# A change to a kernel

A Trainium2 kernel in Tile for eight cores. Each change is traced through the code before it is run; then its result is given, and at the end why.

## The inputs

From the reference program:

~~~python
D_MODEL = 1024
BATCH = 1
SEQ = 512
DEPTH = 1
HEAD_DIM = 64
N_HEADS_FOX = 8
N_HEADS_DIL = 8
D_FOX = N_HEADS_FOX * HEAD_DIM
D_DIL = N_HEADS_DIL * HEAD_DIM
D_MIX = D_FOX + D_DIL
D_PROJ = 3 * D_FOX + 3 * D_DIL + N_HEADS_FOX
DIL_PATTERNS = ((128, 1), (512, 4), (2048, 16))
BLOCK = 128
ROPE_THETA = 10000.0
N_GROUPS = 4
EXPERTS_PER_GROUP = 8
N_EXPERTS = N_GROUPS * EXPERTS_PER_GROUP
TOP_K_INNER = 2
D_EXPERT = 512
EPS = 1e-6
NEG = -1e30
FORGET_BIAS_INIT = 3.0
kernel_name = "hymba_fox_dilated_hmoe_block"
_drawn_inputs = setup_float32
def setup_float32(seed: int = 0) -> dict:
    key = jax.random.key(0)
    ks = jax.random.split(key, 20)
    f32 = jnp.float32
    def nrm(k, shape, scale):
        return jax.random.normal(k, shape, f32) * scale
    def gain(k, shape):
        return 1.0 + 0.02 * jax.random.normal(k, shape, f32)
    return {
        "x": jax.random.normal(ks[0], (BATCH, SEQ, D_MODEL), f32),
        "norm_mix": gain(ks[1], (DEPTH, D_MODEL)),
        "w_in": nrm(ks[2], (DEPTH, D_MODEL, D_PROJ), D_MODEL ** -0.5),
        "b_forget": FORGET_BIAS_INIT + 0.1 * jax.random.normal(ks[3], (DEPTH, N_HEADS_FOX), f32),
        "q_norm_fox": gain(ks[4], (DEPTH, HEAD_DIM)),
        "k_norm_fox": gain(ks[5], (DEPTH, HEAD_DIM)),
        "q_norm_dil": gain(ks[6], (DEPTH, HEAD_DIM)),
        "k_norm_dil": gain(ks[7], (DEPTH, HEAD_DIM)),
        "out_norm_fox": gain(ks[8], (DEPTH, D_FOX)),
        "out_norm_dil": gain(ks[9], (DEPTH, D_DIL)),
        "w_out": nrm(ks[10], (DEPTH, D_MIX, D_MODEL), D_MIX ** -0.5),
        "norm_ffn": gain(ks[11], (DEPTH, D_MODEL)),
        "w_router_group": nrm(ks[12], (DEPTH, D_MODEL, N_GROUPS), D_MODEL ** -0.5),
        "b_router_group": nrm(ks[13], (DEPTH, N_GROUPS), 0.01),
        "w_router_expert": nrm(ks[14], (DEPTH, N_GROUPS, D_MODEL, EXPERTS_PER_GROUP), D_MODEL ** -0.5),
        "b_router_expert": nrm(ks[15], (DEPTH, N_GROUPS, EXPERTS_PER_GROUP), 0.01),
        "w_gate": nrm(ks[16], (DEPTH, N_EXPERTS, D_MODEL, D_EXPERT), D_MODEL ** -0.5),
        "w_up": nrm(ks[17], (DEPTH, N_EXPERTS, D_MODEL, D_EXPERT), D_MODEL ** -0.5),
        "w_down": nrm(ks[18], (DEPTH, N_EXPERTS, D_EXPERT, D_MODEL), D_EXPERT ** -0.5),
    }
def setup_float32(seed=0):
    import zlib
    import numpy as np
    out = dict(_drawn_inputs(seed))
    spreads = {}
    factors = {'q_norm_fox': 10.724,
     'k_norm_fox': 3.373,
     'q_norm_dil': 3.165,
     'k_norm_dil': 3.597,
     'out_norm_dil': 9.021,
     'b_router_group': 29.127,
     'b_router_expert': 25.109,
     'out_norm_fox': 7.506,
     'norm_ffn': 5.72}
    for name, (base, spread) in spreads.items():
        noise = np.random.default_rng([zlib.crc32(name.encode()), seed]).standard_normal(out[name].shape)
        drawn = base * np.exp(spread * noise) if base else spread * noise
        out[name] = __import__('jax').numpy.asarray(drawn.astype(out[name].dtype))
    for name, factor in factors.items():
        out[name] = (out[name] * factor).astype(out[name].dtype)
    return out
def setup_inputs():
    return {k: jnp.asarray(v).astype(jnp.bfloat16) for k, v in setup_float32(0).items()}
~~~

## The kernel

This version passes the check below.

~~~python
import numpy as np
import ml_dtypes
import concourse.bass as bass
import concourse.tile as tile
from concourse import mybir
F32 = mybir.dt.float32
BF16 = mybir.dt.bfloat16
FP16 = mybir.dt.float16
I32 = mybir.dt.int32
ALU = mybir.AluOpType
ACTF = mybir.ActivationFunctionType
AX = mybir.AxisListType
EPS = 1e-6
CAP = 64
ENG = mybir.EngineType
GROUPS = [list(range(8))]
def input_shard_spec():
    ax = ("core_a", "core_b", "hbm")
    return {
        "w_gate": (None, ax, None, None),
        "w_up": (None, ax, None, None),
        "w_down": (None, ax, None, None),
        "b_forget": (None, ax),
    }
def _tables():
    p = np.arange(128)[:, None]
    c = np.arange(128)[None, :]
    neg = np.float32(-1e30)
    def block(delta):
        d = delta * 128 + p - c
        m = ((d >= 0) & (d <= 128)).astype(np.float64) + ((d >= 0) & (d % 4 == 0)) + ((d >= 0) & (d % 16 == 0))
        return np.where(m > 0, np.log(np.maximum(m, 1)), neg).astype(np.float32)
    bd = np.concatenate([block(3), block(2), block(1), block(0)], axis=1)
    inv_freq = (1.0 / (np.float32(10000.0) ** (np.arange(0, 64, 2, dtype=np.float32) / np.float32(64)))).astype(np.float32)
    ang = (np.arange(512, dtype=np.float32)[:, None] * inv_freq[None, :]).astype(np.float32)
    cos = np.cos(ang.astype(np.float64)).astype(np.float32)
    sin = np.sin(ang.astype(np.float64)).astype(np.float32)
    cosf = np.concatenate([cos, cos], axis=1)
    sinf = np.concatenate([-sin, sin], axis=1)
    rope = np.stack([cosf, sinf], axis=1).reshape(4, 128, 2, 64).transpose(1, 0, 2, 3).reshape(128, 512)
    ident = np.eye(128, dtype=np.float32)
    tri = (p <= c).astype(np.float32)
    pair = ((p % 64) == (c % 64)).astype(np.float32) / 1024.0
    f32 = np.concatenate([ident, pair, tri, bd], axis=1)
    iota = np.broadcast_to(np.arange(1, CAP + 1, dtype=np.float32)[None], (128, CAP))
    cmask = np.where(c <= p, 0.0, neg)
    b16 = np.concatenate([ident, (p < c).astype(np.float32), np.ones((128, 128), np.float32), iota, cmask], axis=1)
    return np.ascontiguousarray(f32), np.ascontiguousarray(rope), b16.astype(ml_dtypes.bfloat16)
def kernel(tc, ins, outs):
    nc = tc.nc
    out = outs[0]
    f32_np, rope_np, b16_np = _tables()
    f32_dram = nc.inline_tensor(f32_np, "tabf")
    rope_dram = nc.inline_tensor(rope_np, "tabr")
    b16_dram = nc.inline_tensor(b16_np, "tabb")
    def ts(o, i, s1, op0, s2=None, op1=ALU.bypass, eng=None, **kw):
        return (eng or nc.vector).tensor_scalar(out=o, in0=i, scalar1=s1, scalar2=s2, op0=op0, op1=op1, **kw)
    def tt(o, a, b, op, eng=None):
        return (eng or nc.vector).tensor_tensor(out=o, in0=a, in1=b, op=op)
    def stt(o, a, s, b, op0, op1, **kw):
        return nc.vector.scalar_tensor_tensor(out=o, in0=a, scalar=s, in1=b, op0=op0, op1=op1, **kw)
    def act(o, i, f, **kw):
        return nc.scalar.activation(out=o, in_=i, func=f, **kw)
    def zipped(*lists):
        n = max(len(x) for x in lists)
        for i in range(n):
            for x in lists:
                for f in x[i * len(x) // n:(i + 1) * len(x) // n]:
                    f()
    with (
        tc.sbuf_pool(name="const", bufs=1) as cst,
        tc.sbuf_pool(name="wts", bufs=1) as wts,
        tc.sbuf_pool(name="work", bufs=1) as wk,
        tc.psum_pool(name="ps", bufs=2) as pp,
        tc.manual_schedule(engines={ENG.PE, ENG.Activation, ENG.DVE, ENG.Pool, ENG.SP}),
    ):
        def psum(tag, dt=F32, cols=512):
            return pp.tile([128, cols], dt, tag=tag, name="ps_" + tag)
        def rsqrt(dst, src, scale, eps, n, np_=128, tag=""):
            m = wk.tile([128, n], F32, name="rs_m" + tag)[:np_]
            y = wk.tile([128, n], F32, name="rs_y" + tag)[:np_]
            a = wk.tile([128, n], F32, name="rs_a" + tag)[:np_]
            return [
                lambda: ts(m, src, scale, ALU.mult, eps, ALU.add),
                lambda: ts(y.bitcast(I32), m.bitcast(I32), -0.5, ALU.mult, float(0x5F1FFFF9), ALU.add),
                lambda: tt(a, y, y, ALU.mult),
                lambda: stt(a, a, -0.703952253, m, ALU.mult, ALU.mult),
                lambda: stt(y, a, 0.703952253 * 2.38924456, y, ALU.add, ALU.mult),
                lambda: tt(a, y, y, ALU.mult),
                lambda: stt(a, a, -0.5, m, ALU.mult, ALU.mult),
                lambda: stt(dst, a, 1.5, y, ALU.add, ALU.mult),
            ]
        pid_v = nc.vector.partition_id()
        early = tc.sbuf_pool(name="early", bufs=1)
        ep = early.__enter__()
        x_sb = ep.tile([128, 4, 1024], BF16, name="x_sb")
        xv = ins["x"][0]
        for t in range(4):
            (nc.sync if t > 1 else nc.scalar).dma_start(out=x_sb[:, t, :], in_=xv[t * 128:(t + 1) * 128, :])
        pid_s = nc.sync.partition_id()
        warm = cst.tile([128, 1], F32, name="warm")
        nc.vector.memset(warm[:], 0.0)
        lf = wk.tile([128, 8], F32, name="lf")
        nc.vector.memset(lf[:, 4:5], 0.0)
        act(warm[:], warm[:], ACTF.Exp)
        w_sb = ep.tile([128, 8, 385], BF16, name="w_sb")
        wv = ins["w_in"][0]
        for g in range(2):
            src = wv[:, g * 1536:(g + 1) * 1536].rearrange("(p k) (j h c) -> p k j h c", p=128, j=3, h=8)
            dst = w_sb[:, :, 0:384].rearrange("p k (j g c) -> p k j g c", j=3, g=2)
            for j in range(3):
                nc.sync.dma_start(out=dst[:, :, j, g, :], in_=src[:, :, j, bass.ds(pid_s, 1), :].rearrange("p k h c -> p k (h c)"))
        nc.sync.dma_start(out=w_sb[:, :, 384:385], in_=wv[:, 3072:3080].rearrange("(p k) h -> p k h", p=128)[:, :, bass.ds(pid_s, 1)])
        tabb = cst.tile([128, b16_np.shape[1]], BF16, name="tabb_sb")
        nc.gpsimd.dma_start(out=tabb[:], in_=b16_dram[:, :])
        gmix = cst.tile([128, 8], BF16, name="gmix")
        nc.gpsimd.dma_start(out=gmix[:], in_=ins["norm_mix"][0].rearrange("(p k) -> p k", p=128))
        gqk = cst.tile([128, 4, 64], BF16, name="gqk")
        for i, n in enumerate(["q_norm_fox", "q_norm_dil", "k_norm_fox", "k_norm_dil"]):
            nc.gpsimd.dma_start(out=gqk[:, i, :], in_=ins[n][0].partition_broadcast(128))
        bfor = cst.tile([128, 1], BF16, name="bfor")
        nc.gpsimd.dma_start(out=bfor[:], in_=ins["b_forget"][0].partition_broadcast(128))
        rope_t = cst.tile([128, 512], F32, name="rope_t")
        nc.sync.dma_start(out=rope_t[:], in_=rope_dram[:, :])
        tabf = cst.tile([128, f32_np.shape[1]], F32, name="tabf_sb")
        nc.sync.dma_start(out=tabf[:], in_=f32_dram[:, :])
        wo = wts.tile([128, 8, 1024], BF16, name="wo")
        wov = ins["w_out"][0]
        nc.sync.dma_start(out=wo[0:64], in_=wov[0:512, :].rearrange("(r p) d -> p r d", p=64))
        nc.sync.dma_start(out=wo[64:128], in_=wov[512:1024, :].rearrange("(r p) d -> p r d", p=64))
        xr = cst.tile([128, 512], BF16, name="xr")
        xt = xv.rearrange("(t s p) d -> s t p d", t=4, s=8)
        for hf in range(2):
            for t in range(4):
                nc.sync.dma_start(
                    out=xr[hf * 64 + t * 16:hf * 64 + (t + 1) * 16, :],
                    in_=xt[bass.ds(pid_s, 1), t, :, hf * 512:(hf + 1) * 512].rearrange("s p d -> (s p) d"),
                )
        ones_f = cst.tile([128, 128], F32, name="ones_f")
        nc.gpsimd.memset(ones_f[:], 1.0)
        ident_h = cst.tile([128, 128], FP16, name="ident_h")
        nc.gpsimd.tensor_copy(ident_h[:], tabb[:, 0:128])
        gqk_f = cst.tile([128, 4, 64], F32, name="gqk_f")
        ts(gqk_f[:, 0:2, :], gqk[:, 0:2, :], 0.125, ALU.mult, eng=nc.gpsimd)
        nc.gpsimd.tensor_copy(gqk_f[:, 2:4, :], gqk[:, 2:4, :])
        bfor_f = cst.tile([128, 1], F32, name="bfor_f")
        nc.gpsimd.tensor_copy(bfor_f[:], bfor[:])
        gout = cst.tile([128, 8], BF16, name="gout")
        nc.gpsimd.dma_start(out=gout[0:64, :], in_=ins["out_norm_fox"][0].rearrange("(r p) -> p r", p=64))
        nc.gpsimd.dma_start(out=gout[64:128, :], in_=ins["out_norm_dil"][0].rearrange("(r p) -> p r", p=64))
        gffn = cst.tile([128, 512], BF16, name="gffn")
        for hf in range(2):
            nc.gpsimd.dma_start(out=gffn[hf * 64:(hf + 1) * 64, :], in_=ins["norm_ffn"][0][hf * 512:(hf + 1) * 512].partition_broadcast(64))
        gfr = cst.tile([128, 8], BF16, name="gfr")
        nc.gpsimd.dma_start(out=gfr[:].rearrange("p (q b) -> p q b", q=4), in_=ins["norm_ffn"][0].rearrange("(q p b) -> p q b", q=4, p=128))
        wr = cst.tile([128, 5, 4, 16], BF16, name="wr")
        nc.gpsimd.dma_start(out=wr[:, 4, :, 0:8], in_=ins["w_router_group"][0].rearrange("(q p b) g -> p q (b g)", q=4, p=128))
        for g in range(4):
            nc.gpsimd.dma_start(out=wr[:, g], in_=ins["w_router_expert"][0][g].rearrange("(q p b) e -> p q (b e)", q=4, p=128))
        br = cst.tile([64, 36], BF16, name="br")
        nc.gpsimd.dma_start(out=br[:, 0:4], in_=ins["b_router_group"][0].partition_broadcast(64))
        nc.gpsimd.dma_start(out=br[:, 4:36], in_=ins["b_router_expert"][0].rearrange("g e -> (g e)").partition_broadcast(64))
        wg, wu, wd = [], [], []
        LOADS = []
        for e in range(4):
            g_ = wts.tile([128, 8, 512], BF16, name=f"wg{e}")
            u_ = wts.tile([128, 8, 512], BF16, name=f"wu{e}")
            d_ = wts.tile([128, 4, 1024], BF16, name=f"wd{e}")
            LOADS.append((g_, ins["w_gate"][0][e]))
            LOADS.append((u_, ins["w_up"][0][e]))
            LOADS.append((d_, ins["w_down"][0][e]))
            wg.append(g_)
            wu.append(u_)
            wd.append(d_)
        def load_weights(lo, hi, hold=False):
            for i in range(lo, hi):
                w_, src = LOADS[i]
                if hold and i == lo:
                    nc.vector.memset(w_[0:1, 0, 0:1], 0.0)
                nc.sync.dma_start(out=w_[:], in_=src.rearrange("(k p) f -> p k f", p=128))
        load_weights(0, 5)
        ident = tabf[:, 0:128]
        pair_f = tabf[:, 128:256]
        tri_f = tabf[:, 256:384]
        bias_d = tabf[:, 384:896]
        rope = rope_t[:].rearrange("p (t s c) -> p t s c", t=4, s=2)
        ident_b = tabb[:, 0:128]
        tri_b = tabb[:, 128:256]
        ones_b = tabb[:, 256:384]
        iota_b = tabb[:, 384:384 + CAP]
        cmask_b = tabb[:, 384 + CAP:512 + CAP]
        gout_f = cst.tile([128, 8], F32, name="gout_f")
        nc.gpsimd.tensor_copy(gout_f[:], gout[:])
        gfr_f = cst.tile([128, 8], F32, name="gfr_f")
        nc.gpsimd.tensor_copy(gfr_f[:], gfr[:])
        wr_f = cst.tile([128, 8, 36], F32, name="wr_f")
        wrv = wr_f[:].rearrange("p (q b) z -> p q b z", q=4)
        gfv = gfr_f[:].rearrange("p (q b) -> p q b", q=4).unsqueeze(3)
        tt(wrv[:, :, :, 0:4], wr[:, 4, :, 0:8].rearrange("p q (b g) -> p q b g", b=2), gfv.to_broadcast([128, 4, 2, 4]), ALU.mult, nc.gpsimd)
        for g in range(4):
            tt(wrv[:, :, :, 4 + g * 8:12 + g * 8], wr[:, g].rearrange("p q (b e) -> p q b e", b=2), gfv.to_broadcast([128, 4, 2, 8]), ALU.mult, nc.gpsimd)
        br_f = cst.tile([64, 36], F32, name="br_f")
        nc.gpsimd.tensor_copy(br_f[:], br[:])
        ssx = wk.tile([128, 4], F32, name="ssx")
        junk = wk.tile([128, 1024], BF16, name="junk")
        junk2 = wk.tile([128, 1024], BF16, name="junk2")
        gmix_f = cst.tile([128, 8], F32, name="gmix_f")
        def ssx_dve(t):
            nc.vector.tensor_tensor_reduce(out=junk2[:], in0=x_sb[:, t, :], in1=x_sb[:, t, :], scale=1.0, scalar=0.0, op0=ALU.mult, op1=ALU.add, accum_out=ssx[:, t:t + 1])
        ssx_dve(0)
        nc.vector.tensor_copy(gmix_f[:], gmix[:])
        ssx_dve(2)
        rx = wk.tile([128, 4], F32, name="rx")
        epsx = wk.tile([128, 4], F32, name="epsx")
        xh = ep.tile([128, 8, 512], BF16, name="xh")
        xl = ep.tile([128, 8, 512], BF16, name="xl")
        xs = x_sb[:].rearrange("p t (c k) -> p t k c", k=8)
        XT = []
        for k2 in range(4):
            pt = psum("ac"[k2 % 2], BF16, 1024)
            XT.append(pt)
        for t in range(4):
            for k in range(8):
                nc.tensor.transpose(XT[k // 2][:, k % 2 * 512 + t * 128:k % 2 * 512 + (t + 1) * 128], xs[:, t, k, :], ident_b)
        for k in (0, 2, 4, 6, 1, 3, 5, 7):
            src = XT[k // 2][:, k % 2 * 512:(k % 2 + 1) * 512]
            act(xh[:, k, :], src, ACTF.Copy, scale=gmix_f[:, k:k + 1])
            stt(xl[:, k, :], src, gmix_f[:, k:k + 1], xh[:, k, :], ALU.mult, ALU.subtract)
        for t in (1, 3):
            act(junk[:], x_sb[:, t, :], ACTF.Square, accum_out=ssx[:, t:t + 1])
        ts(epsx[:], ssx[:], EPS / 1024, ALU.mult, EPS * EPS, ALU.add)
        vv = wk.tile([128, 4, 2, 64], F32, name="vv")
        fz = wk.tile([128, 4], F32, name="fz")
        F = ep.tile([128, 4, 4, 64], F32, name="F")
        H = ep.tile([128, 4, 640], FP16, name="H")
        T = ep.tile([128, 4, 5, 128], FP16, name="T")
        ssq = wk.tile([128, 4, 4], F32, name="ssq")
        rqk = wk.tile([128, 4, 4], F32, name="rqk")
        o_sb = wk.tile([128, 4, 130], F32, name="o_sb")
        ncum = ep.tile([128, 512], F32, name="ncum")
        PS, QN, AT = {}, {}, {}
        def project(t):
            ps = PS[t] = psum("bd"[t % 2])
            for k in (0, 2, 4, 6, 1, 3, 5, 7):
                nc.tensor.matmul(ps[:, 0:385], lhsT=xh[:, k, t * 128:(t + 1) * 128], rhs=w_sb[:, k, :], start=(k == 0), stop=False)
                nc.tensor.matmul(ps[:, 0:385], lhsT=xl[:, k, t * 128:(t + 1) * 128], rhs=w_sb[:, k, :], start=False, stop=(k == 7))
        def squares(t):
            QN[t] = ep.tile([128, 4, 64], F32, name=f"qn{t}", tag="qn", bufs=2)
            act(QN[t][:].rearrange("p j c -> p (j c)"), PS[t][:, 0:256], ACTF.Square)
        def evac(t):
            act(fz[:, t:t + 1], PS[t][:, 384:385], ACTF.Copy, scale=rx[:, t:t + 1])
            act(vv[:, t], PS[t][:, 256:384], ACTF.Copy, scale=rx[:, t:t + 1])
        def chain(t):
            return [
                lambda: nc.vector.tensor_reduce(out=ssq[:, t, :], in_=QN[t][:], axis=AX.X, op=ALU.add),
            ] + rsqrt(rqk[:, t, :], ssq[:, t, :], 1.0 / 64, epsx[:, t:t + 1], 4, tag=f"q{t}")
        def views(t):
            f = F[:, t]
            fd = f.rearrange("p (a b) c -> p a b c", b=2)[:, :, 1, :]
            h_ = H[:, t]
            qhi = h_[:, 0:384].rearrange("p (a b) -> p a b", b=192)[:, :, 0:64]
            khi = h_[:, 256:512].rearrange("p (a d c) -> p a d c", a=2, d=2)
            return f, fd, h_, qhi, khi
        def big(t):
            f, fd, h_, qhi, khi = views(t)
            t1 = ep.tile([128, 2, 64], F32, name=f"t1{t}", tag="t1", bufs=2)
            t2 = ep.tile([128, 2, 64], F32, name=f"t2{t}", tag="t2", bufs=2)
            def rot(hf):
                o = slice(hf * 32, hf * 32 + 32)
                s = slice(32 - hf * 32, 64 - hf * 32)
                tt(t2[:, :, o], fd[:, :, s], rope[:, t, 1, o].unsqueeze(1).to_broadcast([128, 2, 32]), ALU.mult)
            return [
            ] + [
                lambda j=j: stt(f[:, j, :], PS[t][:, j * 64:(j + 1) * 64], rqk[:, t, j:j + 1], gqk_f[:, j, :], ALU.mult, ALU.mult) for j in (1, 3, 0, 2)
            ] + [
                lambda: rot(0),
                lambda: rot(1),
                lambda: tt(t1[:], fd, rope[:, t, 0, :].unsqueeze(1).to_broadcast([128, 2, 64]), ALU.mult),
                lambda: tt(fd, t1[:], t2[:], ALU.add),
                lambda: (k_hi(t), nc.vector.tensor_copy(qhi, f[:, 0:2, :])),
                lambda: tt(h_[:, 64:192].rearrange("p (a c) -> p a c", a=2), f[:, 0:2, :], qhi, ALU.subtract),
                lambda: tt(h_[:, 512:640].rearrange("p (a c) -> p a c", a=2), f[:, 2:4, :], khi[:, :, 0, :], ALU.subtract),
            ]
        def k_hi(t):
            f, fd, h_, qhi, khi = views(t)
            nc.scalar.copy(khi, f[:, 2:4, :].unsqueeze(2).to_broadcast([128, 2, 2, 64]))
        def flip(t, copy):
            pt = psum("a", FP16, 1024)
            for j in range(5):
                nc.tensor.transpose(pt[:, j * 128:(j + 1) * 128], H[:, t, j * 128:(j + 1) * 128], ident_h[:])
            copy(T[:, t].rearrange("p j c -> p (j c)"), pt[:, 0:640])
        def score(t, g):
            n = (t + 1) * 128
            ps = psum("b")
            psv = ps[:, 0:n].rearrange("p (t c) -> p t c", c=128)
            rows = slice(g * 64, g * 64 + 64)
            nc.tensor.matmul(psv, lhsT=T[:, t, g, :], rhs=T[:, 0:t + 1, 2 + g, :], start=True, stop=False)
            nc.tensor.matmul(psv, lhsT=T[rows, t, g, :], rhs=T[rows, 0:t + 1, 4, :], start=False, stop=(g == 1))
            if g == 0:
                nc.tensor.matmul(ps[:, n - 128:n], lhsT=ident_b, rhs=cmask_b, start=False, stop=True)
            AT[t, g] = [ps]
        def lowest(t, g):
            n = (t + 1) * 128
            ps = AT[t, g][0]
            bias = bias_d[:, 512 - n:512] if g else ncum[:, 0:n]
            s = ep.tile([128, 512], F32, name=f"s{g}{t}", tag="s", bufs=3)
            mn = wk.tile([128, 1], F32, name=f"mn{g}{t}")
            nc.vector.tensor_tensor_reduce(out=s[:, 0:n], in0=ps[:, 0:n], in1=bias, scale=-1.0, scalar=3e38, op0=ALU.add, op1=ALU.min, accum_out=mn[:])
            AT[t, g] += [s, mn]
        def expo(t, g):
            n = (t + 1) * 128
            _, s, mn = AT[t, g]
            l = wk.tile([128, 1], F32, name=f"l{g}{t}")
            act(s[:, 0:n], s[:, 0:n], ACTF.Exp, scale=-1.0, bias=mn[:], accum_out=l[:])
            AT[t, g] += [l]
        def flip_p(t, g, copy):
            n = (t + 1) * 128
            s = AT[t, g][1]
            pt = psum("c")
            for k in range(t + 1):
                nc.tensor.transpose(pt[:, k * 128:(k + 1) * 128], s[:, k * 128:(k + 1) * 128], ident)
            pT = ep.tile([128, 512], F32, name=f"pT{g}{t}", tag="pT", bufs=2)
            copy(pT[:, 0:n], pt[:, 0:n])
            AT[t, g] += [pT]
        def pv(t, g):
            pT = AT[t, g][4]
            po = psum("d")
            for k in range(t + 1):
                nc.tensor.matmul(po[:, 0:64], lhsT=pT[:, k * 128:(k + 1) * 128], rhs=vv[:, k, g, :], start=(k == 0), stop=(k == t))
            AT[t, g] += [po]
        def out_o(t, g):
            l, po = AT[t, g][3], AT[t, g][5]
            o_ = o_sb[:, t, g * 64:(g + 1) * 64]
            rl = wk.tile([128, 1], F32, name=f"rl{g}{t}")
            nc.vector.reciprocal(rl[:], l[:])
            ts(o_, po[:, 0:64], rl[:], ALU.mult)
            nc.vector.tensor_tensor_reduce(out=junk2[:, 0:64], in0=o_, in1=o_, scale=1.0, scalar=0.0, op0=ALU.mult, op1=ALU.add, accum_out=o_sb[:, t, 128 + g:129 + g])
        def stir(n):
            pj = psum("c")
            for i in range(n):
                nc.tensor.matmul(pj[:], lhsT=ident_b, rhs=tabb[:, 0:512], start=True, stop=True)
        z = wk.tile([128, 4], F32, name="z")
        az = wk.tile([128, 4], F32, name="az")
        def gate_in():
            ts(z[:], fz[:], bfor_f[:], ALU.add)
            stt(az[:], z[:], -1.0, z[:], ALU.mult, ALU.max)
        def gate_log():
            act(az[:], az[:], ACTF.Exp, scale=-1.0)
            act(az[:], az[:], ACTF.Ln, bias=1.0)
        def gate_out():
            def add(t):
                tt(lf[:, 5 + t:6 + t], lf[:, 4 + t:5 + t], lf[:, t:t + 1], ALU.add)
            return [lambda: stt(lf[:, 0:4], z[:], 0.0, az[:], ALU.min, ALU.subtract), lambda: add(0), lambda: add(1), lambda: add(2)]
        def cumulate():
            pc = psum("a")
            for t in range(4):
                c_ = pc[:, t * 128:(t + 1) * 128]
                nc.tensor.matmul(c_, lhsT=lf[:, t:t + 1].to_broadcast([128, 128]), rhs=tri_f, start=True, stop=(t == 0))
                if t:
                    nc.tensor.matmul(c_, lhsT=lf[:, 4 + t:5 + t].to_broadcast([128, 128]), rhs=ones_f[:], start=False, stop=True)
            act(ncum[:], pc[:], ACTF.Copy, scale=-1.0)
        V, S = nc.vector.tensor_copy, nc.scalar.copy
        project(0)
        squares(0)
        zipped(rsqrt(rx[:], ssx[:], 1.0 / 1024, EPS, 4, tag="x"), chain(0))
        evac(0)
        project(1)
        squares(1)
        evac(1)
        zipped(big(0), chain(1))
        project(2)
        squares(2)
        flip(0, S)
        evac(2)
        zipped(big(1), chain(2))
        project(3)
        score(0, 1)
        squares(3)
        evac(3)
        gate_in()
        flip(1, S)
        lowest(0, 1)
        expo(0, 1)
        gate_log()
        score(1, 1)
        stir(2)
        flip_p(0, 1, S)
        pv(0, 1)
        stir(6)
        nop = [lambda: None]
        zipped(big(2), chain(3), nop * 5 + [lambda: lowest(1, 1)], nop * 12 + gate_out())
        act(warm[:], az[:, 0:1], ACTF.Exp)
        cumulate()
        flip(2, S)
        for f in big(3):
            f()
        expo(1, 1)
        score(2, 1)
        flip_p(1, 1, S)
        pv(1, 1)
        flip(3, V)
        lowest(2, 1)
        expo(2, 1)
        score(3, 1)
        out_o(0, 1)
        lowest(3, 1)
        flip_p(2, 1, S)
        expo(3, 1)
        out_o(1, 1)
        seq = [(2, 1), (3, 1), (3, 0), (2, 0), (1, 0), (0, 0)]
        for i in range(1, len(seq) + 1):
            if i + 1 < len(seq):
                score(*seq[i + 1])
                lowest(*seq[i + 1])
            pv(*seq[i - 1])
            if i < len(seq):
                flip_p(*seq[i], V if i in (1, 3, 5) else S)
            if i + 1 < len(seq):
                expo(*seq[i + 1])
            out_o(*seq[i - 1])
        early.__exit__(None, None, None)
        late = tc.sbuf_pool(name="late", bufs=1, reuse_waits="tile")
        lp = late.__enter__()
        ob = lp.tile([64, 8, 130], F32, name="ob")
        with tc.collective(replica_groups=GROUPS, shared_outs=[ob[:]], sems=1, stream="o") as cc:
            (recv,) = cc.sems
            inc = cc.remote_dma_broadcast_einops(
                ob[:], o_sb[:], remote_sem=recv, rearrange="R (S p) t f -> S (t p) R f", sizes={"S": 8, "p": 16})
            cc.wait_inc(recv, inc, acquire=[ob[:]])
        pw = [psum("b"), psum("d")]
        for c in range(2):
            for hf in range(2):
                nc.tensor.matmul(pw[c][hf * 64:(hf + 1) * 64, 0:256], lhsT=ident_b[:, hf * 64:(hf + 1) * 64], rhs=xr[:, c * 256:(c + 1) * 256], start=True, stop=False, skip_group_check=True)
        stir(14)
        sso = wk.tile([64, 2], F32, name="sso")
        nc.vector.tensor_reduce(out=sso[:], in_=ob[:, :, 128:130].rearrange("p r g -> p g r"), axis=AX.X, op=ALU.add)
        load_weights(5, 8, hold=True)
        rso = wk.tile([64, 2], F32, name="rso")
        for f in rsqrt(rso[:], sso[:], 1.0 / 512, EPS, 2, 64, tag="o"):
            f()
        oT = lp.tile([128, 8, 64], F32, name="oT")
        o_hi = lp.tile([128, 8, 64], FP16, name="o_hi")
        o_lo = lp.tile([128, 8, 64], FP16, name="o_lo")
        for q in range(2):
            r_ = slice(q * 4, q * 4 + 4)
            ts(ob[:, r_, 0:64], ob[:, r_, 0:64], rso[:, 0:1], ALU.mult)
            act(ob[:, r_, 64:128], ob[:, r_, 64:128], ACTF.Copy, scale=rso[:, 1:2])
        PO = []
        for q in range(2):
            pt = psum("a")
            PO.append(pt)
            for r in range(4):
                nc.tensor.transpose(pt[:, r * 64:(r + 1) * 64], ob[:, q * 4 + r, 0:128], ident[0:64, 0:64])
        for q in range(2):
            r_ = slice(q * 4, q * 4 + 4)
            tt(oT[:, r_], PO[q][:, 0:256].rearrange("p (r c) -> p r c", r=4), gout_f[:, r_].unsqueeze(2).to_broadcast([128, 4, 64]), ALU.mult)
            S(o_hi[:, r_], oT[:, r_])
            tt(o_lo[:, r_], oT[:, r_], o_hi[:, r_], ALU.subtract)
        h = wk.tile([128, 512], F32, name="h")
        ssh = wk.tile([128, 2], F32, name="ssh")
        mine = lp.tile([128, 512], BF16, name="mine")
        hT = wk.tile([128, 4, 128], F32, name="hTr")
        for c in range(2):
            for r0 in (0, 4):
                for src in (o_hi, o_lo):
                    for r in range(r0, r0 + 4):
                        for hf in range(2):
                            nc.tensor.matmul(pw[c][hf * 64:(hf + 1) * 64, 0:256], lhsT=src[:, r, :], rhs=wo[:, r, hf * 512 + c * 256:hf * 512 + (c + 1) * 256], start=False, stop=(r == 7 and src is o_lo), skip_group_check=True)
        pm = psum("a")
        PT = []
        for c in range(2):
            cs = slice(c * 256, (c + 1) * 256)
            S(h[:, cs], pw[c][:, 0:256])
            nc.vector.tensor_tensor_reduce(out=junk2[:, 0:256], in0=h[:, cs], in1=h[:, cs], scale=1.0, scalar=0.0, op0=ALU.mult, op1=ALU.add, accum_out=ssh[:, c:c + 1])
            tt(mine[:, cs], h[:, cs], gffn[:, cs], ALU.mult)
            pt = psum("c")
            hv = h[:, cs].rearrange("p (c b) -> p b c", b=2)
            for b in range(2):
                nc.tensor.transpose(pt[:, b * 128:(b + 1) * 128], hv[:, b, :], ident)
            PT.append(pt)
        for c in range(2):
            nc.tensor.matmul(pm[:, 0:1], lhsT=pair_f, rhs=ssh[:, c:c + 1], start=(c == 0), stop=(c == 1))
            S(hT[:, 2 * c:2 * c + 2].rearrange("p b c -> p (b c)"), PT[c][:, 0:256])
        pz = psum("d")
        for i in range(8):
            c, b, hf = i // 4, i // 2 % 2, i % 2
            nc.tensor.matmul(pz[0:64, 0:36], lhsT=hT[:, 2 * c + b, hf * 64:(hf + 1) * 64], rhs=wr_f[:, hf * 4 + c * 2 + b, :], start=(i == 0), stop=(i == 7))
        rh = wk.tile([128, 1], F32, name="rh")
        for f in rsqrt(rh[:], pm[:, 0:1], 1.0, EPS, 1, tag="h"):
            f()
        zr = wk.tile([64, 36], F32, name="zr")
        stt(zr[:], pz[0:64, 0:36], rh[0:64], br_f[:], ALU.mult, ALU.add)
        al = lp.tile([128, 8, 512], BF16, name="al")
        gall = lp.tile([128, 4, 33], F32, name="gall")
        comb = lp.tile([64, 33], F32, name="comb")
        nc.scalar.copy(comb[:, 32:33], rh[0:64])
        with tc.collective(replica_groups=GROUPS, shared_outs=[al[:], gall[:]], sems=2, stream="h") as cc:
            recv_h, recv_g = cc.sems
            inc_h = cc.remote_dma_broadcast_einops(
                al[:], mine[:], remote_sem=recv_h, repeat="R (q p) f -> S (R p) q f", sizes={"q": 8, "p": 16})
            mg = wk.tile([64, 1], F32, name="mg")
            nc.vector.tensor_reduce(out=mg[:], in_=zr[:, 0:4], axis=AX.X, op=ALU.max, negate=True)
            eg = wk.tile([64, 4], F32, name="eg")
            sg = wk.tile([64, 1], F32, name="sg")
            act(eg[:], zr[:, 0:4], ACTF.Exp, bias=mg[:], accum_out=sg[:])
            ng = wk.tile([64, 4], F32, name="ng")
            ts(ng[:], zr[:, 0:4], mg[:], ALU.add, 0.0, ALU.is_lt)
            zm = wk.tile([64, 4, 8], F32, name="zm")
            stt(zm[:], ng[:].unsqueeze(2).to_broadcast([64, 4, 8]), -1e30, zr[:, 4:36].rearrange("p (g e) -> p g e", g=4), ALU.mult, ALU.add)
            zmf = zm[:].rearrange("p g e -> p (g e)")
            top = wk.tile([64, 8], F32, name="top")
            nc.vector.max(top[:], zmf)
            dv = wk.tile([64, 1], F32, name="dv")
            tt(dv[:], top[:, 1:2], top[:, 0:1], ALU.subtract)
            e2 = wk.tile([64, 1], F32, name="e2")
            act(e2[:], dv[:], ACTF.Exp)
            act(warm[0:64], e2[:], ACTF.Silu)
            den = wk.tile([64, 1], F32, name="den")
            c1 = wk.tile([64, 32], F32, name="c1")
            ts(c1[:], zmf, top[:, 0:1], ALU.is_equal)
            c2 = wk.tile([64, 32], F32, name="c2")
            ts(c2[:], zmf, top[:, 1:2], ALU.is_equal)
            stt(den[:], e2[:], 1.0, sg[:], ALU.add, ALU.mult)
            g1 = wk.tile([64, 1], F32, name="g1")
            nc.vector.reciprocal(g1[:], den[:])
            stt(c1[:], c2[:], e2[:], c1[:], ALU.mult, ALU.add)
            ts(comb[:, 0:32], c1[:], g1[:], ALU.mult)
            inc_g = cc.remote_dma_broadcast_einops(
                gall[:], comb[:], remote_sem=recv_g, repeat="R (t p) f -> S (R p) t f", sizes={"t": 4, "p": 16})
            cc.wait_inc(recv_g, inc_g, acquire=[gall[:]])
            cc.wait_inc(recv_h, inc_h, acquire=[al[:]])
        stir(13)
        ga = wk.tile([128, 4, 4], F32, name="ga")
        nc.vector.tensor_copy(ga[:], gall[:, :, bass.ds(pid_v * 4, 4)])
        load_weights(8, 12, hold=True)
        m4 = wk.tile([128, 4, 4], BF16, name="m4")
        ts(m4[:], ga[:], 0.0, ALU.is_gt)
        pc = psum("a")
        m4f = m4[:].rearrange("p t e -> p (t e)")
        nc.tensor.matmul(pc[:, 0:16], lhsT=tri_b, rhs=m4f, start=True, stop=False, skip_group_check=True)
        for t in range(4):
            nc.tensor.matmul(pc[:, 4 * t + 4:20].rearrange("p (t e) -> p t e", e=4), lhsT=ones_b, rhs=m4[:, t, :].unsqueeze(1).to_broadcast([128, 4 - t, 4]), start=False, stop=(t == 3), skip_group_check=True)
        pos = wk.tile([128, 16], F32, name="pos")
        stt(pos[:], pc[:, 0:16], 1.0, m4f, ALU.add, ALU.mult)
        most = wk.tile([128, 1], F32, name="most")
        most_i = wk.tile([128, 1], I32, name="most_i")
        sel = lp.tile([128, 4, 4, CAP], BF16, name="sel")
        selg = lp.tile([128, 4, 4, CAP], BF16, name="selg")
        selr = lp.tile([128, 4, 4, CAP], BF16, name="selr")
        xg = lp.tile([128, 8, 4 * CAP], BF16, name="xg")
        def dispatch(extra=lambda: None):
            for t in range(4):
                tt(sel[:, t], iota_b.unsqueeze(1).to_broadcast([128, 4, CAP]), pos[:, t * 4:(t + 1) * 4].unsqueeze(2).to_broadcast([128, 4, CAP]), ALU.is_equal)
                act(selr[:, t].rearrange("p e c -> p (e c)"), sel[:, t].rearrange("p e c -> p (e c)"), ACTF.Copy, scale=gall[:, t, 32:33])
            extra()
            PG = [psum(t_) for t_ in "bdbd"]
            for t in range(4):
                for d in range(8):
                    ps = PG[d // 2]
                    nc.tensor.matmul(ps[:, d % 2 * 256:(d % 2 + 1) * 256], lhsT=al[:, d // 4 * 4 + t, d % 4 * 128:(d % 4 + 1) * 128], rhs=selr[:, t].rearrange("p e c -> p (e c)"), start=(t == 0 and d % 2 == 0), stop=(t == 3), skip_group_check=True)
            for d2 in range(4):
                (V if d2 % 2 else S)(xg[:, d2 * 2:d2 * 2 + 2, :], PG[d2][:].rearrange("p (d c) -> p d c", d=2))
            for t in range(4):
                tt(selg[:, t], sel[:, t], ga[:, t, :].unsqueeze(2).to_broadcast([128, 4, CAP]), ALU.mult)
        def count():
            nc.vector.tensor_reduce(out=most[:], in_=pc[:, 16:20], axis=AX.X, op=ALU.max)
            nc.vector.tensor_copy(most_i[:], most[:])
        y_sb = lp.tile([128, 2, 1024], BF16, name="y_sb", tag="ob")
        hx = lp.tile([128, 4, 4, CAP], BF16, name="hx")
        selT = lp.tile([128, 2, 512], BF16, name="selT")
        def gate_up(e):
            pgu = psum("a")
            pgv = pgu[:].rearrange("p (u f c) -> p u f c", u=2, f=4)
            for u, w_ in enumerate((wg[e], wu[e])):
                for f in range(4):
                    for k in range(8):
                        nc.tensor.matmul(pgv[:, u, f, :], lhsT=w_[:, k, f * 128:(f + 1) * 128], rhs=xg[:, k, e * CAP:(e + 1) * CAP], start=(k == 0), stop=(k == 7))
            sl = lp.tile([128, 256], F32, name=f"sl{e}", tag="sl", bufs=2)
            act(sl[:], pgu[:, 0:256], ACTF.Silu)
            tt(hx[:, e].rearrange("p f c -> p (f c)"), sl[:], pgu[:, 256:512], ALU.mult)
        def down(pr):
            for j in range(2):
                py = psum("cd"[j])
                pyv = py[:].rearrange("p (h f) -> p h f", h=2)
                for f in range(4):
                    for ei in range(2):
                        e = pr * 2 + ei
                        wdv = wd[e][:, f, :].rearrange("p (h j c) -> p h j c", h=2, j=2)[:, :, j, :]
                        nc.tensor.matmul(pyv[ei * 64:(ei + 1) * 64], lhsT=hx[:, e, f, :], rhs=wdv, start=(f == 0), stop=(f == 3))
                (V if j else S)(y_sb[:, pr, j * 512:(j + 1) * 512], py[:])
        def turn():
            pt = psum("c", BF16, 1024)
            for pr in range(2):
                for t in range(4):
                    nc.tensor.transpose(pt[:, pr * 512 + t * 128:pr * 512 + (t + 1) * 128], selg[:, t, 2 * pr:2 * pr + 2, :].rearrange("p e c -> p (e c)"), ident_b)
            V(selT[:].rearrange("p r c -> p (r c)"), pt[:])
        yt_all = wts.tile([128, 2, 8, 256], BF16, name="yt_all", tag="wo")
        yt = [yt_all[:, j] for j in range(2)]
        def scatter(j, add=False):
            ytv = yt[j].rearrange("p (h t) f -> p h t f", h=2)
            for t in range(4):
                ps = psum("ab"[t % 2])
                psv = ps[:].rearrange("p (h f) -> p h f", h=2)
                for pr in range(2):
                    nc.tensor.matmul(ps[:], lhsT=selT[:, pr, t * 128:(t + 1) * 128], rhs=y_sb[:, pr, j * 512:(j + 1) * 512], start=(pr == 0), stop=(pr == 1))
                if add:
                    tt(ytv[:, :, t, :], psv, ytv[:, :, t, :], ALU.add)
                else:
                    (V if t % 2 else S)(ytv[:, :, t, :], psv)
        dispatch(count)
        n_most = nc.values_load(most_i[0:1, 0:1], min_val=0, max_val=512)
        gate_up(0)
        gate_up(1)
        turn()
        gate_up(2)
        gate_up(3)
        down(0)
        down(1)
        scatter(0)
        scatter(1)
        with tc.If(n_most > CAP, preferred_fallthrough_block=False):
            with tc.For_i(CAP, n_most, CAP):
                ts(pos[:], pos[:], -float(CAP), ALU.add)
                dispatch()
                for e in range(4):
                    gate_up(e)
                turn()
                for pr in range(2):
                    down(pr)
                for j in range(2):
                    scatter(j, True)
        yr = [lp.tile([128, 8, 256], BF16, name=f"yr{j}") for j in range(2)]
        fa = [wts.tile([128, 8, 256], BF16, name=f"fa{j}", tag=f"wg{j}") for j in range(2)]
        fin = [wk.tile([128, 256], BF16, name=f"fin{j}") for j in range(2)]
        def combine(j):
            pf = psum("c")
            for r in range(8):
                nc.tensor.matmul(pf[:, 0:256], lhsT=ident_b, rhs=yr[j][:, r, :], start=(r == 0), stop=(r == 7))
            tt(fin[j][:], pf[:, 0:256], h[:, j * 256:(j + 1) * 256], ALU.add)
        with tc.collective(replica_groups=GROUPS, shared_outs=[yr[0][:], yr[1][:], fa[0][:], fa[1][:]], sems=4, stream="y") as cc:
            def send_y(j):
                return cc.remote_dma_broadcast_einops(yr[j][:], yt[j], remote_sem=cc.sems[j], rearrange="R (S p) q f -> S (q p) R f", sizes={"S": 8, "p": 16})
            def send_f(j):
                return cc.remote_dma_broadcast_einops(fa[j][:], fin[j][:], remote_sem=cc.sems[2 + j], repeat="R (q p) f -> S (R p) q f", sizes={"q": 8, "p": 16})
            y0 = send_y(0)
            y1 = send_y(1)
            stir(4)
            cc.wait_inc(cc.sems[0], y0, acquire=[yr[0][:]])
            combine(0)
            f0 = send_f(0)
            cc.wait_inc(cc.sems[1], y1, acquire=[yr[1][:]])
            combine(1)
            f1 = send_f(1)
            cc.wait_inc(cc.sems[2], f0, acquire=[fa[0][:]])
            cc.wait_inc(cc.sems[3], f1, acquire=[fa[1][:]])
        for j in range(2):
            for hf in range(2):
                (nc.sync if hf else nc.scalar).dma_start(
                    out=out[0].rearrange("(t p) (h j f) -> p h t j f", p=128, h=2, j=2)[:, hf, :, j, :],
                    in_=fa[j][:].rearrange("p (h t) f -> p h t f", h=2)[:, hf])
        late.__exit__(None, None, None)
~~~

## The check

Each version is built for the chip and then run in the instruction-level simulator with its race detector on. The run must end, and the outputs must be finite and agree with the reference within bounds. A version can fail by a data race, a semaphore race, a deadlock, NaN or inf, wrong values, a read of memory that it has not written, or a refusal by the build. The simulator fills memory that was never written with NaN and refuses most reads of bytes that still belong to an earlier tile. Tile gives a tile its slot at its first write; tiles of one tag take their slots in the order in which the code first writes them, while other ready work may be reordered; a deadlock over slots is found when the kernel is built. The race detector takes semaphore waits and drains, with what follows from them, as order. Queue order serves between TensorE's matmuls and transposes, except in the row-tile case below; on another engine it does not order a compute instruction's write after an earlier compute instruction's read, whatever the distance. It also counts as data races, when nothing orders them, two engines on one PSUM bank and 32-partition quadrant, reads included; two matmuls from different row tiles of one tiling mode into one bank and quadrant; and two Pool instructions in which different Q7 cores both read or both write the same 16 partitions, the cores being counted from each operand's start partition. A wait on an engine's compute instruction covers its earlier compute instructions. Most reads of SBUF or PSUM bytes last written under another tensor's name are refused, padding included.

## Change 1, to the kernel above

~~~diff
--- before.py
+++ after.py
@@ -594,7 +594,7 @@
                 for t in range(4):
                     nc.tensor.transpose(pt[:, pr * 512 + t * 128:pr * 512 + (t + 1) * 128], selg[:, t, 2 * pr:2 * pr + 2, :].rearrange("p e c -> p (e c)"), ident_b)
             V(selT[:].rearrange("p r c -> p (r c)"), pt[:])
-        yt_all = wts.tile([128, 2, 8, 256], BF16, name="yt_all", tag="wo")
+        yt_all = wts.tile([128, 4, 8, 256], BF16, name="yt_all", tag="wo")
         yt = [yt_all[:, j] for j in range(2)]
         def scatter(j, add=False):
             ytv = yt[j].rearrange("p (h t) f -> p h t f", h=2)
@@ -616,46 +616,54 @@
         gate_up(3)
         down(0)
         down(1)
-        scatter(0)
-        scatter(1)
-        with tc.If(n_most > CAP, preferred_fallthrough_block=False):
-            with tc.For_i(CAP, n_most, CAP):
-                ts(pos[:], pos[:], -float(CAP), ALU.add)
-                dispatch()
-                for e in range(4):
-                    gate_up(e)
-                turn()
-                for pr in range(2):
-                    down(pr)
-                for j in range(2):
-                    scatter(j, True)
         yr = [lp.tile([128, 8, 256], BF16, name=f"yr{j}") for j in range(2)]
-        fa = [wts.tile([128, 8, 256], BF16, name=f"fa{j}", tag=f"wg{j}") for j in range(2)]
+        fa = [yt_all[:, 2 + j] for j in range(2)]
         fin = [wk.tile([128, 256], BF16, name=f"fin{j}") for j in range(2)]
         def combine(j):
             pf = psum("c")
             for r in range(8):
                 nc.tensor.matmul(pf[:, 0:256], lhsT=ident_b, rhs=yr[j][:, r, :], start=(r == 0), stop=(r == 7))
             tt(fin[j][:], pf[:, 0:256], h[:, j * 256:(j + 1) * 256], ALU.add)
-        with tc.collective(replica_groups=GROUPS, shared_outs=[yr[0][:], yr[1][:], fa[0][:], fa[1][:]], sems=4, stream="y") as cc:
+        with tc.collective(replica_groups=GROUPS, shared_outs=[yr[0][:], yr[1][:], fa[0], fa[1]], sems=4, stream="y") as cc:
             def send_y(j):
                 return cc.remote_dma_broadcast_einops(yr[j][:], yt[j], remote_sem=cc.sems[j], rearrange="R (S p) q f -> S (q p) R f", sizes={"S": 8, "p": 16})
             def send_f(j):
-                return cc.remote_dma_broadcast_einops(fa[j][:], fin[j][:], remote_sem=cc.sems[2 + j], repeat="R (q p) f -> S (R p) q f", sizes={"q": 8, "p": 16})
-            y0 = send_y(0)
-            y1 = send_y(1)
-            stir(4)
-            cc.wait_inc(cc.sems[0], y0, acquire=[yr[0][:]])
-            combine(0)
-            f0 = send_f(0)
-            cc.wait_inc(cc.sems[1], y1, acquire=[yr[1][:]])
-            combine(1)
-            f1 = send_f(1)
-            cc.wait_inc(cc.sems[2], f0, acquire=[fa[0][:]])
-            cc.wait_inc(cc.sems[3], f1, acquire=[fa[1][:]])
+                return cc.remote_dma_broadcast_einops(fa[j], fin[j][:], remote_sem=cc.sems[2 + j], repeat="R (q p) f -> S (R p) q f", sizes={"q": 8, "p": 16})
+            def finish(more):
+                scatter(0)
+                if more:
+                    scatter(1)
+                    with tc.For_i(CAP, n_most, CAP):
+                        ts(pos[:], pos[:], -float(CAP), ALU.add)
+                        dispatch()
+                        for e in range(4):
+                            gate_up(e)
+                        turn()
+                        for pr in range(2):
+                            down(pr)
+                        for j in range(2):
+                            scatter(j, True)
+                y0 = send_y(0)
+                if not more:
+                    scatter(1)
+                y1 = send_y(1)
+                if not more:
+                    stir(4)
+                cc.wait_inc(cc.sems[0], y0, acquire=[yr[0][:]])
+                combine(0)
+                f0 = send_f(0)
+                cc.wait_inc(cc.sems[1], y1, acquire=[yr[1][:]])
+                combine(1)
+                f1 = send_f(1)
+                cc.wait_inc(cc.sems[2], f0, acquire=[fa[0]])
+                cc.wait_inc(cc.sems[3], f1, acquire=[fa[1]])
+            with tc.If(n_most > CAP, preferred_fallthrough_block=False) as some:
+                finish(True)
+            with some.Else():
+                finish(False)
         for j in range(2):
             for hf in range(2):
                 (nc.sync if hf else nc.scalar).dma_start(
                     out=out[0].rearrange("(t p) (h j f) -> p h t j f", p=128, h=2, j=2)[:, hf, :, j, :],
-                    in_=fa[j][:].rearrange("p (h t) f -> p h t f", h=2)[:, hf])
+                    in_=fa[j].rearrange("p (h t) f -> p h t f", h=2)[:, hf])
         late.__exit__(None, None, None)
~~~

### Trace

1. The diff, hunk by hunk.
 - `yt_all` goes from `[128, 2, 8, 256]` to `[128, 4, 8, 256]`, in pool `wts`, tag `wo`; `yt` still names planes 0 and 1.
 - The two straight-line scatters and the `tc.If`/`For_i` block leave their place after `down(1)`.
 - `fa` leaves tags `wg0` and `wg1` and becomes `yt_all[:, 2 + j]`, an access pattern, so `[:]` disappears from its uses.
 - The collective on stream `y` opens before the scatters. Its body becomes `finish(more)`, traced once in `If` and once in `Else`, with sems 0 to 3, PSUM tags a, b, c (and d in the loop), `yr` and `fin`.
 - The Else branch moves `send_y(0)` ahead of `scatter(1)`; the If branch has no `stir(4)`.
 - The output DMAs read `fa[j].rearrange(...)`.

2. Space. `wo` is `[128, 8, 1024]` BF16: 8 * 1024 * 2 = 16384 bytes per partition. The new `yt_all` is 4 * 8 * 256 * 2 = 16384 bytes. Tag `wo` is sized to its largest tile, so the slot does not grow. `wg0` and `wg1` keep their 8192 bytes for the weights. `yr` is still two 4096-byte tiles. No space refusal can come from here.

3. Is `wo` finished before peers or scatters write its bytes? The last readers of `wo` are the output-projection matmuls with `rhs=wo[:, r, hf * 512 + ...]`. They feed `pw`, then `h`, `mine`, the `h` collective and everything after. Local scatter writes are several dependent stages later. A remote write of `fa` on this core comes from a peer's `send_f(0)`, which follows that peer's `wait_inc(cc.sems[0], y0)`. That wait needs the y0 share of all eight cores, this one included. This core's y0 follows its own scatter, hence its own projection. The chain of data orders `wo` before `fa`, whenever the ready signal is sent.

4. Do the planes of `yt_all` collide? Plane j spans bytes j * 4096 to (j+1) * 4096 in each partition. `scatter(0)` writes plane 0, `scatter(1)` plane 1; `ytv` splits 8 as h=2, t=4, and t = 0, 1, 3 with both h touches q = t and 4+t, so all eight rows are filled. `fa[0]` lands on 8192 to 12288, `fa[1]` on 12288 to 16384. The reads of `send_y(j)` and the arrivals of `fa` are disjoint.

5. Was the old home of `fa` a problem once the collective opens early, and is it still? In `finish(True)` the loop runs `gate_up(e)` and reads `wg[0]`, `wg[1]` while the collective is open. With `fa` under `wg0`, the weights would have been given away. `fa = [yt_all[:, 2 + j] for j in range(2)]` removes that: nothing in the loop touches planes 2 and 3.

6. `yr` opened early: do remote y shares land on live bytes? `yr` is in `late`, with its own names, so no tile of `late` shares the slot. Earlier tenants are the `early` tiles, dead since the attention; a peer's y send follows two complete all-core exchanges, `o` and `h`. The first is fed by `o_sb`, the last product of that attention. No live byte is hit.

7. The branches by hand. `n_most` is computed per core from `most_i`, so cores may take different branches. A core with counts at most 64 takes Else: `scatter(0)`, y0, `scatter(1)`, y1, waits. A core with, say, 100 takes If: both scatters, one trip with `pos` less 64, both planes added to, then y0 and y1. With 150 there are trips at 64 and 128. In each trip `dispatch()` rewrites `sel`, `selr`, `xg`, `selg`; `down` rewrites `y_sb`; `scatter(j, True)` reads and writes plane j. No send is in flight yet, as `y0 = send_y(0)` follows the loop. Either way a core issues y0, y1, f0, f1 exactly once, and each peer gets the same amounts.

8. Can diverging cores hang? The slow core waits for nobody in its loop. Fast cores stop at `cc.wait_inc(cc.sems[0], ...)` until its y0 comes. It then reaches the same waits, already partly met. No cycle across cores exists.

9. Can the loop's back edge wipe a receive semaphore? A fast peer may raise `sems[0]` here while the loop runs. The back edge resets the semaphores of the loop; the sems of the collective are obtained outside it and not used in it. The printed lines put none of them in the reset set. How the builder chooses that set is left out.

10. Semaphore values. Each branch has one send and one wait per semaphore, and `y0`, `y1`, `f0`, `f1` are local to each call of `finish`. Only one branch executes, so a wait on the value returned by its own send is met by eight peers' shares. If the builder summed the two branches, the Else wait would be doubled and never met; those lines are left out. Likewise the line where a send waits for peers' readiness, at the entry or at a first send, is left out.

11. PSUM slots. Else: scatter uses a, b, a, b twice, `stir` takes c, then `combine` c and c, two slots rotating. If: the loop uses a to d as before and then c, c. The readers of each of `combine`'s c slots are the `tt` into `fin[j]`, before reuse. `preferred_fallthrough_block` and Else directly following If fit the documented form. A scatter's evacuation on DVE and ACT goes to distinct tags, hence distinct banks: t even on a, t odd on b.

12. Operands and values. In the Else branch `send_y(0)` needs `scatter(0)` only, and `combine(0)` reads `yr[0]` after the acquire. `fin[j]` is written once per path, before `send_f(j)`. `fa[j]` receives 8 * 16 = 128 partitions, 8 rows of 256, so the output DMA reads no unwritten byte; the name is `yt_all` on every core. The sums are the same as before. `fa[j].rearrange` on an access pattern is the form `yt[j].rearrange` already has.

13. Added neighbours. Removing `stir(4)` in the If branch affects only PE warmth. `stir(4)` in Else writes tag c, which nobody reads. Moving `scatter(1)` behind `send_y(0)` overlaps a read of plane 0 with writes of plane 1, which are disjoint.

14. Weighing. No data fault follows from the printed lines. The riskiest new access is the remote write of `fa` into the bytes of `wo`; it is closed by `cc.wait_inc(cc.sems[0], y0, ...)` standing before `send_f(0)` on every core. The remaining risk is the builder's treatment of one collective whose sends, waits and acquires occur in both branches, which would show as a hang or a refusal. The forecast is a pass, with a hang as the next candidate.

Verdict before the run: it passes the check (chance of passing: 66 in 100).

### Result

The version passed the check.

## Why change 1 passed

A near version deadlocked:

~~~text
concourse.bass_interp.DeadlockException: Deadlock detected!
Tile fa0_1369 (needed by I-1374, InstRemoteDMABroadcastHostgenTriggerAnt from kernel.py::627) is waiting for a slot of tag 'wg0' of pool 'wts' (bufs=1); all of that tag's slots are held by wg0_186.
Tile fa1_1370 (needed by I-1374, InstRemoteDMABroadcastHostgenTriggerAnt from kernel.py::627) is waiting for a slot of tag 'wg1' of pool 'wts' (bufs=1); all of that tag's slots are held by wg1_189.
If the tiles on a line above must be live at the same time, raise bufs= for their tag or give some of them another tag.
[cut]
~~~

From that version to this one (the hunks that bear on the fault; 2 others are left out):

~~~diff
--- before.py
+++ after.py
@@ -595,5 +595,5 @@
                     nc.tensor.transpose(pt[:, pr * 512 + t * 128:pr * 512 + (t + 1) * 128], selg[:, t, 2 * pr:2 * pr + 2, :].rearrange("p e c -> p (e c)"), ident_b)
             V(selT[:].rearrange("p r c -> p (r c)"), pt[:])
-        yt_all = wts.tile([128, 2, 8, 256], BF16, name="yt_all", tag="wo")
+        yt_all = wts.tile([128, 4, 8, 256], BF16, name="yt_all", tag="wo")
         yt = [yt_all[:, j] for j in range(2)]
         def scatter(j, add=False):
@@ -618,5 +618,5 @@
         down(1)
         yr = [lp.tile([128, 8, 256], BF16, name=f"yr{j}") for j in range(2)]
-        fa = [wts.tile([128, 8, 256], BF16, name=f"fa{j}", tag=f"wg{j}") for j in range(2)]
+        fa = [yt_all[:, 2 + j] for j in range(2)]
         fin = [wk.tile([128, 256], BF16, name=f"fin{j}") for j in range(2)]
         def combine(j):
@@ -625,9 +625,9 @@
                 nc.tensor.matmul(pf[:, 0:256], lhsT=ident_b, rhs=yr[j][:, r, :], start=(r == 0), stop=(r == 7))
             tt(fin[j][:], pf[:, 0:256], h[:, j * 256:(j + 1) * 256], ALU.add)
-        with tc.collective(replica_groups=GROUPS, shared_outs=[yr[0][:], yr[1][:], fa[0][:], fa[1][:]], sems=4, stream="y") as cc:
+        with tc.collective(replica_groups=GROUPS, shared_outs=[yr[0][:], yr[1][:], fa[0], fa[1]], sems=4, stream="y") as cc:
             def send_y(j):
                 return cc.remote_dma_broadcast_einops(yr[j][:], yt[j], remote_sem=cc.sems[j], rearrange="R (S p) q f -> S (q p) R f", sizes={"S": 8, "p": 16})
             def send_f(j):
-                return cc.remote_dma_broadcast_einops(fa[j][:], fin[j][:], remote_sem=cc.sems[2 + j], repeat="R (q p) f -> S (R p) q f", sizes={"q": 8, "p": 16})
+                return cc.remote_dma_broadcast_einops(fa[j], fin[j][:], remote_sem=cc.sems[2 + j], repeat="R (q p) f -> S (R p) q f", sizes={"q": 8, "p": 16})
             def finish(more):
                 scatter(0)
~~~

The risk was where the shared outputs get their slots. The opening `with tc.collective(... shared_outs=[...], stream="y")` now stands before the `If`, while the overflow loop inside the first arm still runs `gate_up(e)`, which reads `wg[0]` and `wg[1]`.

In the near version `fa` had tags `wg0` and `wg1` at bufs=1. Its message names one instruction, I-1374, that needs both `fa0` and `fa1`. Counted from the hunk headers, its source line is the `with tc.collective(` line, not either `send_f`. So that instruction needed both slots while `wg0_186` and `wg1_189` held them for readers that come later in the code, inside the arm. That is a cycle at build, so nothing reached a chip. In the kernel before the change the collective opened after the whole `If`, so the weights' last readers came first.

Here `fa = [yt_all[:, 2 + j] for j in range(2)]` puts the targets in tag `wo`. The last readers of `wo` are the output-projection matmuls, well before the opening. `yt_all` at `[128, 4, 8, 256]` takes 16384 bytes, exactly the size of `wo`, and planes 2 and 3 are touched by nothing in the loop.

The deciding rule, from the message and the order of the code: a slot held by a tile with readers still to come cannot serve an instruction that must come before them.

The trace in hindsight. The forecast was right. Step 5 decided it, by seeing that the loop reads the weights while the collective is open.

False in step 5: "the weights would have been given away"; the slot is withheld and the build deadlocks, with the collective's opening as the waiter.

False in step 4: "t = 0, 1, 3 with both h"; those give six rows, and the loop's t = 0 to 3 gives eight.

False in step 8: "Fast cores stop at `cc.wait_inc(cc.sems[0], ...)`"; it executes nothing, and the reads of `yr` in `combine(0)` wait. Steps 3 and 14 make the same slip: `send_f(0)` is held back by those reads, through `fin[0]`, and not by the wait line itself.

Steps 9, 10 and 14 rested on left-out builder lines. The result settles the refusal, and the hang for the arms that ran. Totals are kept per arm, not summed, and after the join the largest counts. Whether any core ran the loop is not printed, so the result does not by itself settle step 9's back edge.

To carry over. When a Tile collective is opened earlier, check that the old tile in each shared output's slot has no reader after the opening line, loops and arms included, and not merely before the send that fills it.
